# A change to a kernel

A Trainium2 kernel in Tile for eight cores. Each change is traced through the code before it is run; then its result is given, and at the end why.

## The inputs

From the reference program:

~~~python
D_MODEL = 1024
BATCH = 1
SEQ = 1024
DEPTH = 1
GRID_W = 64
CTX_LEN = 256
N_HEADS = 8
N_KV_HEADS = 2
HEAD_DIM = 128
Q_PER_KV = N_HEADS // N_KV_HEADS
ATTN_WIDTH = N_HEADS * HEAD_DIM
KV_WIDTH = N_KV_HEADS * HEAD_DIM
WINDOW = 128
BLOCK = 128
ROPE_THETA = 10000.0
D_RNN = D_MODEL
N_LRU_BLOCKS = 16
LRU_BLOCK = D_RNN // N_LRU_BLOCKS
LRU_C = 8.0
LRU_CONV_W = 4
LRU_CONV_LEFT = 2
N_DIRS = 2
D_FF = 3 * D_MODEL
FFN_CONV_W = 3
N_MOD = 6
EPS = 1e-6
NEG_INF = -1e30
IN_SPLITS = (D_RNN, D_RNN, ATTN_WIDTH, KV_WIDTH, KV_WIDTH, D_MODEL, D_MODEL)
D_IN = sum(IN_SPLITS)
kernel_name = 'hybrid_rglru_swa_convffn_prefix_dit'
_drawn_inputs = setup_float32
def setup_float32(seed: int = 0) -> dict:
    key = jax.random.key(0)
    ks = jax.random.split(key, 32)
    def nrm(k, shape, scale):
        return jax.random.normal(k, shape, jnp.float32) * scale
    u = jax.random.uniform(ks[14], (DEPTH, N_DIRS, D_RNN), jnp.float32, 0.9, 0.999)
    a0 = u ** (1.0 / LRU_C)
    return {
        'x': nrm(ks[0], (BATCH, SEQ, D_MODEL), 1.0),
        'c': nrm(ks[1], (BATCH, D_MODEL), 1.0),
        'ctx': nrm(ks[2], (BATCH, CTX_LEN, D_MODEL), 1.0),
        'c_ctx': nrm(ks[3], (D_MODEL,), 1.0),
        'w_mod': nrm(ks[4], (DEPTH, D_MODEL, N_MOD * D_MODEL), 0.5 * D_MODEL ** -0.5),
        'b_mod': nrm(ks[5], (DEPTH, N_MOD * D_MODEL), 0.02),
        'norm1_w': 1.0 + nrm(ks[6], (DEPTH, D_MODEL), 0.02),
        'w_in': nrm(ks[7], (DEPTH, D_MODEL, D_IN), D_MODEL ** -0.5),
        'lru_conv_w': nrm(ks[8], (DEPTH, LRU_CONV_W, D_RNN), LRU_CONV_W ** -0.5),
        'lru_conv_b': nrm(ks[9], (DEPTH, D_RNN), 0.02),
        'gate_a_w': nrm(ks[10], (DEPTH, N_DIRS, N_LRU_BLOCKS, LRU_BLOCK, LRU_BLOCK), LRU_BLOCK ** -0.5),
        'gate_a_b': nrm(ks[11], (DEPTH, N_DIRS, D_RNN), 0.02),
        'gate_x_w': nrm(ks[12], (DEPTH, N_DIRS, N_LRU_BLOCKS, LRU_BLOCK, LRU_BLOCK), LRU_BLOCK ** -0.5),
        'gate_x_b': nrm(ks[13], (DEPTH, N_DIRS, D_RNN), 0.02),
        'lru_lambda': jnp.log(a0) - jnp.log1p(-a0),
        'sink_logit': nrm(ks[15], (DEPTH, N_HEADS), 0.5),
        'w_o_rnn': nrm(ks[16], (DEPTH, D_RNN, D_MODEL), D_RNN ** -0.5),
        'w_o_attn': nrm(ks[17], (DEPTH, ATTN_WIDTH, D_MODEL), ATTN_WIDTH ** -0.5),
        'w_out': nrm(ks[18], (DEPTH, D_MODEL, D_MODEL), D_MODEL ** -0.5),
        'norm2_w': 1.0 + nrm(ks[19], (DEPTH, D_MODEL), 0.02),
        'w_up': nrm(ks[20], (DEPTH, D_MODEL, 2 * D_FF), D_MODEL ** -0.5),
        'ffn_conv_w': nrm(ks[21], (DEPTH, FFN_CONV_W, 2 * D_FF), FFN_CONV_W ** -0.5),
        'ffn_conv_b': nrm(ks[22], (DEPTH, 2 * D_FF), 0.02),
        'w_down': nrm(ks[23], (DEPTH, D_FF, D_MODEL), D_FF ** -0.5),
        'final_norm_w': 1.0 + nrm(ks[24], (D_MODEL,), 0.02),
    }
def setup_float32(seed=0):
    import zlib
    import numpy as np
    out = dict(_drawn_inputs(seed))
    spreads = {}
    factors = {'ctx': 2.918,
     'norm1_w': 6.571,
     'gate_a_b': 21.744,
     'gate_x_b': 8.0,
     'sink_logit': 8.0,
     'norm2_w': 8.0,
     'ffn_conv_b': 8.0,
     'final_norm_w': 8.028}
    for name, (base, spread) in spreads.items():
        noise = np.random.default_rng([zlib.crc32(name.encode()), seed]).standard_normal(out[name].shape)
        drawn = base * np.exp(spread * noise) if base else spread * noise
        out[name] = __import__('jax').numpy.asarray(drawn.astype(out[name].dtype))
    for name, factor in factors.items():
        out[name] = (out[name] * factor).astype(out[name].dtype)
    return out
def setup_inputs():
    return {k: jnp.asarray(v).astype(jnp.bfloat16) for k, v in setup_float32(0).items()}
~~~

## The kernel

This version passes the check below.

~~~python
import numpy as np
import concourse.bass as bass
from concourse import mybir
from concourse.libnrt import PhysicalAddress, get_dma_mask_from_physical, logical_to_physical_core_id
BF = mybir.dt.bfloat16
F32 = mybir.dt.float32
OP = mybir.AluOpType
AF = mybir.ActivationFunctionType
AX = mybir.AxisListType
CORES = ("core_a", "core_b", "hbm")
GROUPS = [list(range(8))]
NEG = -1e30
EPS = 1e-6
def input_shard_spec():
    return {
        "x": (None, CORES, None),
        "ctx": (None, CORES, None),
        "c": (None, CORES),
        "c_ctx": (CORES,),
        "w_mod": (None, CORES, None),
        "lru_conv_w": (None, None, CORES),
        "lru_conv_b": (None, CORES),
        "gate_a_w": (None, None, CORES, None, None),
        "gate_a_b": (None, None, CORES),
        "gate_x_w": (None, None, CORES, None, None),
        "gate_x_b": (None, None, CORES),
        "lru_lambda": (None, None, CORES),
        "sink_logit": (None, CORES),
    }
def _consts():
    ident = np.eye(128, dtype=np.float32)
    perm = np.zeros((128, 128), np.float32)
    for m in range(128):
        partner = m + 32 if (m // 32) % 2 == 0 else m - 32
        perm[partner, m] = 1.0
    i = np.arange(128)[:, None]
    j = np.arange(128)[None, :]
    mprev = np.where(j >= i, 0.0, NEG)
    mnext = np.where(j <= i, 0.0, NEG)
    inv = 10000.0 ** (-np.arange(0, 64, 2, dtype=np.float64) / 64.0)
    t = np.arange(1024)
    cos = np.zeros((128, 1024))
    sin = np.zeros((128, 1024))
    for p in range(128):
        pos = (t // 64) if p < 64 else (t % 64)
        ang = pos * inv[p % 32]
        cos[p] = np.cos(ang)
        sin[p] = np.sin(ang) * (1.0 if (p // 32) % 2 == 0 else -1.0)
    cs = np.zeros((2, 128, 64))
    for k, full in enumerate((cos, sin)):
        cs[k, 0:64, 0:16] = full[0:64, ::64]
        cs[k, 64:128] = full[64:128, 0:64]
    return np.concatenate([ident, perm, mprev, mnext, cs[0], cs[1], cos, sin], axis=1)
def _bc(ap, n):
    dims = [list(d) for d in ap.ap]
    return bass.AP(tensor=ap.tensor, offset=ap.offset, ap=[dims[0], [0, n]] + dims[1:])
def kernel(tc, ins, outs):
    nc = tc.nc
    from ml_dtypes import bfloat16
    cst_d = nc.inline_tensor(_consts().astype(bfloat16), name="cst")
    E = mybir.EngineType
    with (
        tc.sbuf_pool(name="base", bufs=1) as base,
        tc.psum_pool(name="ps", bufs=2) as ps,
        tc.manual_schedule(engines={E.PE, E.Activation, E.DVE, E.SP, E.Pool}),
    ):
        _body(tc, nc, ins, outs, cst_d, base, ps)
def _body(tc, nc, ins, outs, cst_d, base, ps):
    V, S, G, T = nc.vector, nc.scalar, nc.gpsimd, nc.tensor
    dma = nc.sync.dma_start
    sc_q = float(128 ** -0.5)
    SYNC = mybir.DependencyInfo(mybir.DependencyClass.Sync, mybir.DependencyReason.DATA)
    def after(d, inst):
        tc.add_manual_dep(d.ins, inst.ins.name, SYNC, reason="pace the load")
        return d
    def carve(ap):
        return ap.rearrange("p (a b) -> p a b", a=8)
    def mm(nm="mm"):
        return ps.tile([128, 512], F32, name=nm, tag="mm", bufs=4)
    def big(nm="S"):
        return ps.tile([128, 1024], F32, name=nm, tag="S", bufs=2)
    def send(cc, sem, d, s, **pat):
        inc = cc.remote_dma_broadcast_einops(d, s, remote_sem=cc.sems[sem], **pat)
        cc.wait_inc(cc.sems[sem], inc, acquire=[d])
    AG = dict(repeat="R p f -> S p R f")
    A2A = dict(rearrange="R p S f -> S p R f")
    cst = base.tile([128, 640], BF, name="cst_sb")
    rope = base.tile([128, 2, 1024], BF, name="rope")
    ident, perm = cst[:, 0:128], cst[:, 128:256]
    mprev, mnext = cst[:, 256:384], cst[:, 384:512]
    cosT, sinT = rope[:, 0], rope[:, 1]
    csO = base.tile([128, 2, 128], BF, name="csO")
    hxT = base.tile([128, 8, 1280], BF, name="hxT")
    xg_ = base.tile([128, 10240], BF, name="xg", tag="xg")
    xg = xg_[:, 0:8192].rearrange("p (j r f) -> p j r f", j=4, r=8)
    xgc = xg_[:, 8192:10240].rearrange("p (r f) -> p r f", r=8)
    xo = base.tile([128, 1024], BF, name="xo")
    xoT = base.tile([128, 8, 128], BF, name="xoT")
    w5 = base.tile([128, 5, 8, 128], BF, name="w5", tag="w5")
    wkv = base.tile([128, 8, 512], BF, name="wkv")
    wor = base.tile([128, 8, 1024], BF, name="wor", tag="wor")
    woa = base.tile([128, 8, 1024], BF, name="woa", tag="woa")
    wup = base.tile([128, 8, 2, 384], BF, name="wup")
    wmod2 = base.tile([128, 4096], BF, name="wmod2")
    fnA = base.tile([128, 512], BF, name="fnA")
    prA = base.tile([128, 56], F32, name="prA")
    prB = base.tile([128, 11], F32, name="prB")
    prC = base.tile([128, 32], F32, name="prC")
    mod1 = base.tile([128, 16, 2], F32, name="mod1")
    mod2 = base.tile([128, 32], F32, name="mod2")
    s1 = base.tile([128, 8, 2], F32, name="s1")
    s2 = base.tile([128, 8], F32, name="s2")
    g1h = base.tile([128, 8], F32, name="g1h")
    onesb = base.tile([128, 128], BF, name="onesb")
    onec = base.tile([128, 1], F32, name="onec")
    epsc = base.tile([128, 1], F32, name="epsc")
    dum = base.tile([128, 1], F32, name="dum")
    sinkb = base.tile([128, 1], BF, name="sinkb")
    c1 = base.tile([128, 2], F32, name="c1")
    nc1 = base.tile([128, 2], F32, name="nc1")
    gb_h = base.tile([128, 4], F32, name="gb_h")
    cdiag = base.tile([128, 4, 128], BF, name="cdiag")
    gw = base.tile([128, 4, 128], BF, name="gw")
    sh2b = base.tile([128, 8], BF, name="sh2b")
    prowB = base.tile([11, 128], BF, name="prowB")
    prowC = base.tile([32, 128], BF, name="prowC")
    p2s = base.tile([128, 32], F32, name="p2s")
    p2g = base.tile([128, 8, 32], F32, name="p2g")
    sil = base.tile([128, 2], BF, name="sil")
    negB = base.tile([128, 6], F32, name="negB")
    bup = base.tile([128, 6], F32, name="bup")
    early_cm = tc.sbuf_pool(name="early", bufs=1)
    early = early_cm.__enter__()
    cc2 = early.tile([128, 2], BF, name="cc2")
    wmod1 = early.tile([128, 2048], BF, name="wmod1")
    cx = early.tile([32, 1024], BF, name="cx")
    prowA = early.tile([56, 128], BF, name="prowA")
    w_in = ins["w_in"]
    dma(out=xo[:], in_=ins["x"][0])
    S.dma_start(out=cc2[:, 0:1], in_=ins["c"][:, :].rearrange("a b -> b a"))
    S.dma_start(out=cc2[:, 1:2], in_=ins["c_ctx"][:].unsqueeze(1))
    dma(out=cx[:], in_=ins["ctx"][0])
    dma(out=wmod1[:], in_=ins["w_mod"][0, :, 0:2048])
    dma(out=cst[:], in_=cst_d[:, 0:640])
    pid = nc.sync.partition_id()
    def load_w(slot, off):
        return dma(out=w5[:, slot], in_=w_in[0, :, bass.ds(off, 128)].rearrange("(k p) c -> p k c", p=128))
    load_w(0, pid * 128)
    dma(out=prowA[0:8, :], in_=ins["norm1_w"][0].rearrange("(k p) -> k p", p=128))
    dma(out=prowA[8:56, :], in_=ins["b_mod"][0].rearrange("(k p) -> k p", p=128))
    dma(out=prowB[0:4, :], in_=ins["lru_conv_w"][0])
    dma(out=prowB[4:5, :], in_=ins["lru_conv_b"][:, :])
    dma(out=prowB[5:7, :], in_=ins["gate_a_b"][0])
    dma(out=prowB[7:9, :], in_=ins["gate_x_b"][0])
    dma(out=prowB[9:11, :], in_=ins["lru_lambda"][0])
    V.memset(onec[:], 1.0)
    V.memset(epsc[:], EPS)
    V.memset(onesb[:], 1.0)
    G.memset(gw[:], 0.0)
    th = early.tile([128, 2], F32, name="th")
    junk = early.tile([128, 1024], BF, name="junk")
    junk2 = early.tile([32, 1024], BF, name="junk2")
    ssq = early.tile([128, 2], F32, name="ssq")
    rstd = early.tile([128, 2], F32, name="rstd")
    S.activation(dum[:], onec[:], AF.Exp)
    V.tensor_scalar(th[:], cc2[:], -80.0, None, OP.max)
    S.activation(th[:], th[:], AF.Exp, scale=-1.0)
    S.activation(dum[:], onec[:], AF.Sqrt)
    V.scalar_tensor_tensor(junk[:], xo[:], 1.0, xo[:], OP.mult, OP.mult, accum_out=ssq[:, 0:1])
    V.tensor_scalar(th[:], th[:], 1.0, None, OP.add)
    V.reciprocal(th[:], th[:])
    V.tensor_tensor(sil[:], th[:], cc2[:], OP.mult)
    S.activation(rstd[:, 0:1], ssq[:, 0:1], AF.Sqrt, scale=1.0 / 1024, bias=epsc[:])
    S.activation(junk2[:], cx[:], AF.Square, accum_out=ssq[0:32, 1:2])
    S.activation(rstd[0:32, 1:2], ssq[0:32, 1:2], AF.Sqrt, scale=1.0 / 1024, bias=epsc[0:32, :])
    pm1 = mm("pm1")
    for ct in range(16):
        T.matmul(pm1[:, 2 * ct:2 * ct + 2], wmod1[:, 128 * ct:128 * ct + 128], sil[:], start=True, stop=True)
    p1s = early.tile([128, 32], F32, name="p1s")
    p1g = early.tile([128, 8, 32], F32, name="p1g")
    dgx = early.tile([128, 128], BF, name="dgx")
    dgc = early.tile([32, 32], BF, name="dgc")
    V.reciprocal(rstd[:, 0:1], rstd[:, 0:1])
    V.tensor_scalar(dgx[:], ident, rstd[:, 0:1], None, OP.mult)
    V.tensor_copy(p1s[:], pm1[:, 0:32])
    front = tc.collective(replica_groups=GROUPS, shared_outs=[p1g[:], xg_[:]], sems=6)
    cc = front.__enter__()
    send(cc, 0, p1g[:], p1s[:], **AG)
    xs = early.tile([128, 8, 128], BF, name="xs")
    xsc = early.tile([128, 8, 32], BF, name="xsc")
    for j in range(4):
        p = mm("xt")
        for kk in range(2):
            k = 2 * j + kk
            T.matmul(p[:, 128 * kk:128 * kk + 128], xo[:, 128 * k:128 * k + 128], dgx[:], start=True, stop=True)
        dst = xs[:, 2 * j:2 * j + 2, :].rearrange("p k f -> p (k f)")
        if j % 2 == 0:
            V.tensor_copy(dst, p[:, 0:256])
        else:
            S.copy(dst, p[:, 0:256])
    V.reciprocal(rstd[0:32, 1:2], rstd[0:32, 1:2])
    V.tensor_scalar(dgc[:], ident[0:32, 0:32], rstd[0:32, 1:2], None, OP.mult)
    pxc = big("pxc")
    for k in range(8):
        T.matmul(pxc[:, 32 * k:32 * k + 32], cx[:, 128 * k:128 * k + 128], dgc[:], start=True, stop=True)
    S.copy(xsc[:].rearrange("p k f -> p (k f)"), pxc[:, 0:256])
    def send_x(j):
        send(cc, 1 + j, xg[:, j], xs[:, 2 * j:2 * j + 2, :].rearrange("p k f -> p (k f)"), **AG)
    send_x(0)
    send_x(1)
    send(cc, 5, xgc, xsc[:].rearrange("p k f -> p (k f)"), **AG)
    send_x(2)
    send_x(3)
    front.__exit__(None, None, None)
    def spread_table(k):
        small = cst[:, 512 + 64 * k:576 + 64 * k]
        lo, hi = small[0:64, 0:16], small[64:128, :]
        G.tensor_copy(rope[0:64, k, :].rearrange("p (a b) -> p a b", a=16),
                      bass.AP(tensor=lo.tensor, offset=lo.offset, ap=[list(lo.ap[0]), [1, 16], [0, 64]]))
        G.tensor_copy(rope[64:128, k, :].rearrange("p (a b) -> p a b", a=16),
                      bass.AP(tensor=hi.tensor, offset=hi.offset, ap=[list(hi.ap[0]), [0, 16], [1, 64]]))
    spread_table(0)
    spread_table(1)
    pt = mm("ptA")
    T.transpose(pt[:].bitcast(BF)[:, 0:56], prowA[:, :], ident[0:56, 0:56])
    V.tensor_copy(prA[:], pt[:].bitcast(BF)[:, 0:56])
    n1w, bmod, n2w = prA[:, 0:8], prA[:, 8:56], prC[:, 24:32]
    V.tensor_reduce(mod1[:].rearrange("p a b -> p (a b)"), p1g[:].rearrange("p r f -> p f r"), AX.X, OP.add)
    for j in range(2):
        V.tensor_tensor(mod1[:, :, j], mod1[:, :, j], bmod[:, 0:16], OP.add)
        es = V.scalar_tensor_tensor(s1[:, :, j], mod1[:, 8:16, j], 1.0, n1w, OP.add, OP.mult)
    after(load_w(2, pid * 128 + 1024), es)
    for h in range(2):
        dma(out=wkv[:, 4 * h:4 * h + 4, :],
            in_=w_in[0, 512 * h:512 * h + 512, 3072:3584].rearrange("(k p) c -> p k c", p=128))
    for g, nm in ((0, "gate_a_w"), (1, "gate_x_w")):
        for b in range(2):
            dma(out=gw[64 * b:64 * b + 64, g::2, 64 * b:64 * b + 64],
                in_=ins[nm][0, :, b].rearrange("d c e -> c d e"))
    load_w(1, pid * 128 + 2048)
    dma(out=csO[:], in_=cst_d[:, 640:2688].rearrange("p (a c) -> p a c", a=2)[:, :, bass.ds(pid * 128, 128)])
    load_w(3, pid * 128 + 3584)
    load_w(4, pid * 128 + 4608)
    for h in range(2):
        dma(out=wup[:, :, h, :],
            in_=ins["w_up"][0, :, bass.ds(pid * 384 + 3072 * h, 384)].rearrange("(k p) c -> p k c", p=128))
    for h in range(2):
        for w in range(3):
            fr = ins["ffn_conv_w"][0, w, bass.ds(pid * 384 + 3072 * h, 384)]
            o = 9 * h + 3 * w
            dma(out=prowC[o:o + 3, :], in_=fr.rearrange("(c p) -> c p", p=128))
        if h == 0:
            dma(out=prowC[24:32, :], in_=ins["norm2_w"][0].rearrange("(k p) -> k p", p=128))
        fb = ins["ffn_conv_b"][0, bass.ds(pid * 384 + 3072 * h, 384)]
        dma(out=prowC[18 + 3 * h:21 + 3 * h, :], in_=fb.rearrange("(c p) -> c p", p=128))
    dma(out=sinkb[:], in_=bass.AP(tensor=ins["sink_logit"], offset=0, ap=[[0, 128], [1, 1]]))
    px = mm("px")
    pxb = px[:].bitcast(BF)
    for k in range(8):
        T.transpose(pxb[:, 128 * k:128 * k + 128], xo[:, 128 * k:128 * k + 128], ident)
    S.copy(xoT[:].rearrange("p k q -> p (k q)"), pxb)
    ptB = mm("ptB")
    T.transpose(ptB[:].bitcast(BF)[:, 0:11], prowB[:, :], ident[0:11, 0:11])
    warm = mm("warm")
    for _ in range(2):
        T.matmul(warm[:], ident, cst[:, 0:512], start=True, stop=True)
    prx, prc = big("prx"), mm("prc")
    def mod_x(k):
        j, kk = k // 2, k % 2
        V.tensor_scalar(hxT[:, k, 0:1024].rearrange("p (r t) -> p r t", r=8), xg[:, j, :, 128 * kk:128 * kk + 128],
                        s1[:, k, 0:1], mod1[:, k, 0:1], OP.mult, OP.add)
        for c_ in range(2):
            T.matmul(prx[:, 512 * c_:512 * c_ + 512], w5[:, 0, k, :], hxT[:, k, 512 * c_:512 * c_ + 512],
                     start=(k == 0), stop=(k == 7))
    def mod_c(k, on_act=False):
        dst, src = hxT[:, k, 1024:1280].rearrange("p (r t) -> p r t", r=8), xgc[:, :, 32 * k:32 * k + 32]
        if on_act:
            S.activation(dst, src, AF.Identity, scale=s1[:, k, 1:2], bias=mod1[:, k, 1:2])
        else:
            V.tensor_scalar(dst, src, s1[:, k, 1:2], mod1[:, k, 1:2], OP.mult, OP.add)
        T.matmul(prc[:, 0:256], w5[:, 0, k, :], hxT[:, k, 1024:1280], start=(k == 0), stop=(k == 7))
    for k in range(4):
        mod_x(k)
    V.tensor_copy(prB[:], ptB[:].bitcast(BF)[:, 0:11])
    cvb = prB[:, 4:5]
    lam = prB[:, 9:11]
    t_a = early.tile([128, 2], F32, name="t_a")
    t_b = early.tile([128, 2], F32, name="t_b")
    V.tensor_scalar(t_a[:], lam, -1.0, None, OP.mult)
    V.tensor_tensor(t_b[:], t_a[:], lam, OP.max)
    S.activation(t_b[:], t_b[:], AF.Exp, scale=-1.0)
    S.activation(t_b[:], t_b[:], AF.Ln, bias=onec[:])
    S.activation(dum[:], onec[:], AF.Gelu_apprx_tanh)
    for d in range(2):
        V.tensor_scalar(gb_h[:, 2 * d:2 * d + 1], prB[:, 5 + d:6 + d], 0.5, None, OP.mult)
        V.tensor_scalar(gb_h[:, 2 * d + 1:2 * d + 2], prB[:, 7 + d:8 + d], 0.5, None, OP.mult)
    for k in range(4):
        G.tensor_scalar(cdiag[:, k, :], ident, prB[:, k:k + 1], None, OP.mult)
    for k in range(4):
        mod_c(k)
    for k in range(4, 6):
        mod_x(k)
    for k in range(4, 8):
        mod_c(k, k > 5)
    for k in range(6, 8):
        mod_x(k)
    hso = base.tile([128, 8, 160], BF, name="hso")
    for k in range(8):
        G.tensor_scalar(hso[:, k, 0:128], xs[:, k, :], s1[:, k, 0:1], mod1[:, k, 0:1], OP.mult, OP.add)
        G.tensor_scalar(hso[:, k, 128:160], xsc[:, k, :], s1[:, k, 1:2], mod1[:, k, 1:2], OP.mult, OP.add)
    V.scalar_tensor_tensor(t_a[:], t_a[:], 0.0, t_b[:], OP.max, OP.add)
    V.tensor_scalar(c1[:], t_a[:], 4.0, None, OP.mult)
    V.tensor_scalar(nc1[:], t_a[:], -4.0, None, OP.mult)
    early_cm.__exit__(None, None, None)
    mid_cm = tc.sbuf_pool(name="mid", bufs=1, reuse_waits="tile")
    mid = mid_cm.__enter__()
    rxp = mid.tile([128, 1286], BF, name="rxp", tag="rxp")
    for lo, hi in ((0, 2), (258, 261), (1285, 1286)):
        V.memset(rxp[:, lo:hi], 0.0)
    V.tensor_copy(rxp[:, 2:258], prc[:, 0:256])
    V.tensor_copy(rxp[:, 261:773], prx[:, 0:512])
    S.copy(rxp[:, 773:1285], prx[:, 512:1024])
    CH = ((0, 512), (512, 512), (1024, 256))
    xc = mid.tile([128, 1536], BF, name="xc")
    qc = mid.tile([128, 1024], BF, name="qc")
    gl = mid.tile([128, 1024], BF, name="gl")
    qss = []
    def q_chunk(c_):
        if not qss:
            qss.append(mid.tile([128, 1286], BF, name="qs", tag="rxp"))
        qs = qss[0]
        sl = slice(512 * c_, 512 * c_ + 512)
        p = mm("pq")
        for k in range(8):
            T.matmul(p[:], w5[:, 1, k, :], hxT[:, k, sl], start=(k == 0), stop=(k == 7))
        return p
    def q_trig(c_, p):
        qs = qss[0]
        sl = slice(512 * c_, 512 * c_ + 512)
        V.tensor_tensor(qc[:, sl], p[:], cosT[:, sl], OP.mult)
        V.tensor_tensor(qs[:, sl], p[:], sinT[:, sl], OP.mult)
    def rg_chunk(c_):
        sl = slice(512 * c_, 512 * c_ + 512)
        p = mm("rg")
        for k in range(8):
            T.matmul(p[:], w5[:, 2, k, :], hxT[:, k, sl], start=(k == 0), stop=(k == 7))
        S.activation(gl[:, sl], p[:], AF.Gelu_apprx_tanh)
    def conv1d(lo, n):
        o = 0 if lo == 1024 else 259 + lo
        p = mm("cv")
        for k in range(4):
            T.matmul(p[:, 0:n], cdiag[:, k, :], rxp[:, o + k:o + k + n], start=(k == 0), stop=(k == 3))
        if lo == 1024:
            S.activation(xc[:, 0:256], p[:, 0:256], AF.Identity, bias=cvb)
            V.tensor_copy(xc[:, 1280:1536], xc[:, 0:256])
        else:
            V.tensor_scalar(xc[:, 256 + lo:256 + lo + n], p[:, 0:n], cvb, None, OP.add)
    rr = [None, None]
    ii = [None, None]
    aa = [None, None]
    tt = [None, None]
    ss = [None, None]
    def gate(d, g):
        xo_ = 256 * d
        if g == 0:
            rr[d] = dst = mid.tile([128, 1280], F32, name=f"r{d}", tag=f"r{d}")
        else:
            ii[d] = dst = mid.tile([128, 1280], BF, name=f"i{d}")
        pa, pb = big("gS"), mm("gm")
        for c_ in range(2):
            T.matmul(pa[:, 512 * c_:512 * c_ + 512], gw[:, 2 * d + g, :], xc[:, xo_ + 512 * c_:xo_ + 512 * c_ + 512],
                     start=True, stop=True)
        T.matmul(pb[:, 0:256], gw[:, 2 * d + g, :], xc[:, xo_ + 1024:xo_ + 1280], start=True, stop=True)
        bias = gb_h[:, 2 * d + g:2 * d + g + 1]
        S.activation(dst[:, 0:1024], pa[:], AF.Tanh, scale=0.5, bias=bias)
        S.activation(dst[:, 1024:1280], pb[:, 0:256], AF.Tanh, scale=0.5, bias=bias)
    def decay(d):
        aa[d] = mid.tile([128, 1280], F32, name=f"a{d}")
        tt[d] = mid.tile([128, 1280], BF, name=f"t{d}")
        S.activation(aa[d][:], rr[d][:], AF.Exp, scale=nc1[:, d:d + 1], bias=nc1[:, d:d + 1])
        S.activation(tt[d][:], rr[d][:], AF.Tanh, scale=c1[:, d:d + 1], bias=c1[:, d:d + 1])
    def inject_sq(d):
        ss[d] = mid.tile([128, 1280], BF, name=f"s{d}")
        (V, G)[d].tensor_tensor(ss[d][:], aa[d][:], aa[d][:], OP.mult)
    def inject(d):
        V.tensor_scalar(ss[d][:], ss[d][:], 1.0, None, OP.add)
        return V.tensor_tensor(ss[d][:], ss[d][:], tt[d][:], OP.mult)
    xis = [None, None]
    def gated_mult(d):
        xis[d] = mid.tile([128, 1280], BF, name=f"xi{d}", tag="xi")
        G.tensor_tensor(xis[d][:], ii[d][:], xc[:, 256 * d:256 * d + 1280], OP.mult)
    def gated_add(d):
        G.tensor_tensor(ii[d][:], xis[d][:], xc[:, 256 * d:256 * d + 1280], OP.add)
    def load_sq(w, nm, h):
        return dma(out=w[:, 4 * h:4 * h + 4, :],
                   in_=ins[nm][0, 512 * h:512 * h + 512, :].rearrange("(k p) c -> p k c", p=128))
    rg_chunk(0)
    conv1d(*CH[2])
    conv1d(*CH[0])
    conv1d(*CH[1])
    gate(0, 0)
    gate(0, 1)
    gated_mult(0)
    gated_add(0)
    rg_chunk(1)
    gate(1, 0)
    gate(1, 1)
    S.activation(dum[:], onec[:], AF.Exp)
    pkk, pvv = mm("pkk"), mm("pvv")
    for hd in range(2):
        for k in range(8):
            T.matmul(pkk[:, 160 * hd:160 * hd + 160], wkv[:, k, 128 * hd:128 * hd + 128], hso[:, k, :],
                     start=(k == 0), stop=(k == 7))
    for k in range(8):
        T.matmul(pvv[:, 0:256], hso[:, k, 0:128], wkv[:, k, 256:512], start=(k == 0), stop=(k == 7))
    for hd in range(2):
        for k in range(8):
            T.matmul(pvv[:, 256 + 32 * hd:288 + 32 * hd], wkv[:, k, 256 + 128 * hd:384 + 128 * hd], hso[:, k, 128:160],
                     start=(k == 0), stop=(k == 7))
    kvt = mid.tile([128, 2, 320], BF, name="kvt")
    kc_ = mid.tile([128, 2, 2, 128], BF, name="kc_")
    V.tensor_copy(kvt[:, :, 0:160], pkk[:, 0:320].rearrange("p (h f) -> p h f", h=2))
    for hd in range(2):
        for a_ in range(2):
            V.tensor_tensor(kc_[:, a_, hd, :], kvt[:, hd, 0:128], csO[:, a_, :], OP.mult)
    pk = mm("pk")
    for hd in range(2):
        T.matmul(pk[:, 128 * hd:128 * hd + 128], ident, kc_[:, 0, hd, :], start=True, stop=False)
        T.matmul(pk[:, 128 * hd:128 * hd + 128], perm, kc_[:, 1, hd, :], start=False, stop=True)
    V.tensor_copy(kvt[:, :, 160:288], pvv[:, 0:256].rearrange("p (h f) -> p h f", h=2))
    V.tensor_copy(kvt[:, :, 288:320], pvv[:, 256:320].rearrange("p (h f) -> p h f", h=2))
    V.tensor_copy(kvt[:, :, 0:128], pk[:, 0:256].rearrange("p (a b) -> p a b", a=2))
    kvs = mid.tile([128, 8, 320], BF, name="kvs", tag="kvs")
    for hd in range(2):
        ekv = V.tensor_copy(kvs[:, 4 * hd:4 * hd + 4, :], _bc(kvt[:, hd, :], 4))
    kvr = mid.tile([128, 8, 320], BF, name="kvr")
    land = base.tile([128, 8, 512], BF, name="land", tag="wkv")
    land = land[:].rearrange("p a b -> p (a b)")
    gabT = land[:, 0:2048].rearrange("p (s g f) -> p s g f", s=8, g=2)
    yrT = carve(land[:, 2048:3072])
    yaT = carve(land[:, 3072:4096])
    middle = tc.collective(replica_groups=GROUPS, shared_outs=[kvr[:], p2g[:], land], sems=5)
    cc = middle.__enter__()
    send(cc, 0, kvr[:], kvs[:], **A2A)
    after(dma(out=wmod2[:], in_=ins["w_mod"][0, :, 2048:6144]), ekv)
    load_sq(wor, "w_o_rnn", 0)
    qT = mid.tile([128, 1024], BF, name="qT")
    vct = mid.tile([128, 8, 32], BF, name="vct")
    decay(0)
    gated_mult(1)
    inject_sq(0)
    q_trig(0, q_chunk(0))
    inject(0)
    decay(1)
    pq1 = q_chunk(1)
    inject_sq(1)
    gated_add(1)
    V.tensor_copy(vct[:], kvr[:, :, 288:320])
    load_sq(wor, "w_o_rnn", 1)
    vv = mid.tile([128, 2, 128], BF, name="vv")
    def q_rope(c_):
        sl = slice(512 * c_, 512 * c_ + 512)
        p = mm("qr")
        T.matmul(p[:], ident, qc[:, sl], start=True, stop=False)
        T.matmul(p[:], perm, qss[0][:, sl], start=False, stop=True)
        S.activation(qT[:, sl], p[:], AF.Copy, scale=sc_q)
    def v_tokens():
        pv = mm("pv")
        pvb = pv[:].bitcast(BF)
        for t in range(2):
            T.transpose(pvb[:, 128 * t:128 * t + 128], vct[:, 4 * t:4 * t + 4, :].rearrange("p a b -> p (a b)"), ident)
        S.copy(vv[:].rearrange("p a b -> p (a b)"), pvb[:, 0:256])
    load_sq(woa, "w_o_attn", 0)
    wout_ = base.tile([128, 10240], BF, name="wout", tag="xg")
    wout = wout_[:, 0:8192].rearrange("p (k c) -> p k c", k=8)
    gg = [None, None]
    hs = []
    ww = []
    def weigh(d, eng):
        gg[d] = mid.tile([128, 1280], BF, name=f"g{d}", tag=f"s{d}")
        eng.tensor_tensor(gg[d][:], ii[d][:], ww[d][:], OP.mult)
    def scan(d, half):
        g_ = gg[d]
        if half == 0:
            hs.append(mid.tile([128, 1280], BF, name=f"h{d}", tag=f"i{d}"))
        h = hs[d]
        sl = slice(640 * half, 640 * half + 640) if d == 0 else slice(1279 - 640 * half, 639 if half == 0 else None, -1)
        init = 0.0 if half == 0 else (h[:, 639:640] if d == 0 else h[:, 640:641])
        V.tensor_tensor_scan(h[:, sl], aa[d][:, sl], g_[:, sl], init, OP.mult, OP.add)
    def rnn_out():
        yr = mid.tile([128, 1024], BF, name="yr")
        G.tensor_tensor(yr[:], hs[0][:, 256:1280], hs[1][:, 0:1024], OP.add)
        ey_ = G.tensor_tensor(yr[:], yr[:], gl[:], OP.mult)
        send(cc, 2, yrT, yr[:].rearrange("p (s f) -> p s f", s=8), **A2A)
        return ey_
    ya = mid.tile([128, 8, 320], BF, name="ya", tag="kvs")[:].rearrange("p a b -> p (a b)")
    gab = mid.tile([128, 1280], F32, name="gab", tag="r0")[:].bitcast(BF)[:, 0:2048].rearrange("p (s g f) -> p s g f", s=8, g=2)
    st_ = {}
    def blocks(b):
        return [x for x in (b - 1, b, b + 1) if 0 <= x < 8]
    def scores(b):
        blks = blocks(b)
        nl = 128 * len(blks)
        lo = 512 - nl
        sp = big("sp")
        q = qT[:, 128 * b:128 * b + 128]
        masks = ([(lo, mprev)] if b > 0 else []) + ([(384, mnext)] if b < 7 else [])
        T.matmul(sp[:, lo:512], q, kvr[:, blks[0]:blks[-1] + 1, 0:128], start=True, stop=False)
        for mi, (mo, mk) in enumerate(masks):
            T.matmul(sp[:, mo:mo + 128], ident, mk, start=False, stop=(mi == len(masks) - 1))
        T.matmul(sp[:, 512:768], q, kvr[:, :, 128:160], start=True, stop=True)
        T.matmul(sp[:, 768:769], onesb[0:1, :], sinkb[0:1, :], start=True, stop=True)
        nm = mid.tile([128, 1], F32, name="nm", bufs=3)
        den = mid.tile([128, 1], F32, name="den", bufs=3)
        P = mid.tile([128, 642], BF, name="P", bufs=3)
        n = 769 - lo
        V.tensor_reduce(nm[:], sp[:, lo:769], AX.X, OP.max, negate=True)
        S.activation(P[:, 0:n], sp[:, lo:769], AF.Exp, bias=nm[:], accum_out=den[:])
        st_[b] = [P, den, n - 1, None]
    def normalise(b):
        P, den, n, _ = st_[b]
        V.reciprocal(den[:], den[:])
        V.tensor_scalar(P[:, 0:n], P[:, 0:n], den[:], None, OP.mult)
    def transposes(b):
        P, den, n, _ = st_[b]
        pt_ = mm("pT")
        pt = pt_[:].bitcast(BF)
        for x in range(n // 128):
            T.transpose(pt[:, 128 * x:128 * x + 128], P[:, 128 * x:128 * x + 128], ident)
        PT = mid.tile([128, 640], BF, name="PT", bufs=2)
        if b in (0, 1, 3, 5, 7):
            V.tensor_copy(PT[:, 0:n], pt[:, 0:n])
        else:
            S.copy(PT[:, 0:n], pt[:, 0:n])
        st_[b][3] = PT
    def output(b, cols=()):
        P, den, n, PT = st_.pop(b)
        po = mm("po")
        tiles = blocks(b) + [8, 9]
        for x, tl in enumerate(tiles):
            T.matmul(po[:, 0:128], kvr[:, tl, 160:288] if tl < 8 else vv[:, tl - 8, :], PT[:, 128 * x:128 * x + 128], start=(x == 0), stop=(x == len(tiles) - 1))
        for j, col in enumerate(cols):
            h, c_ = col // 3, col % 3
            for k in range(8):
                T.matmul(po[:, 128 + j:129 + j], wup[:, k, h, 128 * c_:128 * c_ + 128], sh2b[:, k:k + 1], start=(k == 0), stop=(k == 7))
            S.activation(negB[:, col:col + 1], po[:, 128 + j:129 + j], AF.Copy, scale=-1.0)
        return S.copy(ya[:, 128 * b:128 * b + 128], po[:, 0:128])
    gps = {}
    def gate_mm(i, ks=range(8)):
        gi, c_ = i // 2, i % 2
        if 0 in ks:
            gps[i] = mm("ga")
        p = gps[i]
        for k in ks:
            T.matmul(p[:], w5[:, 3 + gi, k, :], hxT[:, k, 512 * c_:512 * c_ + 512], start=(k == 0), stop=(k == 7))
    def gate_act(i):
        gi, c_ = i // 2, i % 2
        S.activation(gab[:, 4 * c_:4 * c_ + 4, gi, :], gps[i][:].rearrange("p (s f) -> p s f", s=4), AF.Tanh, scale=0.5)
    def merge_part(p, w, src, gq, c_, o=None):
        ct = 4 * gq + c_
        o = 128 * c_ if o is None else o
        for k in range(8):
            T.matmul(p[:, o:o + 128], w[:, k, 128 * ct:128 * ct + 128], src[:, k, :], start=(k == 0), stop=(k == 7))
    sh2, g2 = mod2[:, 8:16], mod2[:, 24:32]
    def conv_params():
        pc = mm("pc")
        pcb = pc[:].bitcast(BF)
        T.transpose(pcb[:, 0:32], prowC[:, :], ident[0:32, 0:32])
        V.tensor_copy(prC[:], pcb[:, 0:32])
    def up_shift():
        taps = prC[:, 0:18].rearrange("p (h w c) -> p h w c", h=2, w=3)
        bq = bup[:].rearrange("p (h c) -> p h c", h=2)
        G.tensor_tensor(bq, taps[:, :, 0, :], taps[:, :, 1, :], OP.add)
        G.tensor_tensor(bq, bq, taps[:, :, 2, :], OP.add)
        G.tensor_tensor(bup[:], bup[:], negB[:], OP.mult)
        G.tensor_tensor(bup[:], prC[:, 18:24], bup[:], OP.subtract)
    def root(d):
        w_ = mid.tile([128, 1280], BF, name=f"w{d}", tag=f"t{d}")
        S.activation(w_[:], ss[d][:], AF.Sqrt, scale=0.25)
        ww.append(w_)
    def mod_partial():
        pm2 = mm("pm2")
        for ct in range(32):
            T.matmul(pm2[:, ct:ct + 1], wmod2[:, 128 * ct:128 * ct + 128], sil[:, 0:1], start=True, stop=True)
        ep = V.tensor_copy(p2s[:], pm2[:, 0:32])
        send(cc, 1, p2g[:], p2s[:], **AG)
        after(load_sq(woa, "w_o_attn", 1), ep)
        for h in range(2):
            load_sq(wout, "w_out", h)
    def mod_total():
        G.tensor_tensor(p2g[:, 0:4, :], p2g[:, 0:4, :], p2g[:, 4:8, :], OP.add)
        G.tensor_tensor(p2g[:, 0:2, :], p2g[:, 0:2, :], p2g[:, 2:4, :], OP.add)
        G.tensor_tensor(mod2[:], p2g[:, 0, :], p2g[:, 1, :], OP.add)
        G.tensor_tensor(mod2[:], mod2[:], bmod[:, 16:48], OP.add)
        G.tensor_copy(sh2b[:], sh2)
        G.tensor_scalar(g1h[:], mod2[:, 0:8], 0.5, None, OP.mult)
        G.tensor_scalar(s2[:], mod2[:, 16:24], 1.0, None, OP.add)
        G.tensor_tensor(s2[:], s2[:], n2w, OP.mult)
    gate_mm(0)
    q_rope(0)
    scores(0)
    scores(1)
    q_trig(1, pq1)
    v_tokens()
    gate_mm(1)
    conv_params()
    gate_act(0)
    S.activation(dum[:], onec[:], AF.Sqrt)
    normalise(0)
    normalise(1)
    transposes(0)
    inject(1)
    output(0)
    root(0)
    transposes(1)
    root(1)
    S.activation(dum[:], onec[:], AF.Exp)
    output(1)
    scores(2)
    weigh(0, V)
    mod_partial()
    scores(3)
    gate_act(1)
    scan(0, 0)
    q_rope(1)
    normalise(2)
    transposes(2)
    gate_mm(2)
    mod_total()
    scan(0, 1)
    scores(4)
    output(2, (0,))
    normalise(3)
    weigh(1, V)
    transposes(3)
    gate_act(2)
    scores(5)
    gate_mm(3, range(4))
    scan(1, 0)
    output(3, (1,))
    normalise(4)
    transposes(4)
    scores(6)
    gate_mm(3, range(4, 8))
    scan(1, 1)
    ey = rnn_out()
    output(4, (2,))
    normalise(5)
    scores(7)
    transposes(5)
    gate_act(3)
    send(cc, 3, gabT.rearrange("p s g f -> p s (g f)"), gab.rearrange("p s g f -> p s (g f)"), **A2A)
    output(5, (3,))
    normalise(6)
    transposes(6)
    output(6, (4, 5))
    normalise(7)
    transposes(7)
    ey = output(7)
    send(cc, 4, yaT, carve(ya[:, 0:1024]), **A2A)
    up_shift()
    pRs = [mm("mg"), mm("mg")]
    for gq in range(2):
        for c_ in range(4):
            merge_part(pRs[gq], wor, yrT, gq, c_)
    middle.__exit__(None, None, None)
    w_down = ins["w_down"][0].rearrange("(r c p) d -> c p r d", r=8, c=3)
    wd = [base.tile([128, 8, 1024], BF, name="wd0", tag="wor")]
    def load_wd(c, h):
        return dma(out=wd[c][:, 4 * h:4 * h + 4, :], in_=w_down[c][:, 4 * h:4 * h + 4, :])
    after(load_wd(0, 0), ey)
    m12 = mid.tile([128, 1280], F32, name="m12", tag="r1")[:].bitcast(BF)
    m1 = m12[:, 0:1024].rearrange("p (a b) -> p a b", a=8)
    m2 = m12[:, 1024:2048].rearrange("p (a b) -> p a b", a=8)
    def merge_gate(dst, gi, p, o, c0, n):
        sl = slice(c0, c0 + n)
        return V.scalar_tensor_tensor(dst[:, sl, :], gabT[:, sl, gi, :], 1.0,
                                      p[:, o:o + 128 * n].rearrange("p (s f) -> p s f", s=n), OP.add, OP.mult)
    for gq in range(2):
        merge_gate(m1, 0, pRs[gq], 0, 4 * gq, 4)
    for c0, n in ((0, 4), (4, 2), (6, 2)):
        p = mm("mg")
        for c_ in range(n):
            merge_part(p, woa, yaT, 0, c0 + c_, o=128 * c_)
        em = merge_gate(m2, 1, p, 0, c0, n)
        V.tensor_tensor(m1[:, c0:c0 + n, :], m1[:, c0:c0 + n, :], m2[:, c0:c0 + n, :], OP.add)
    fn_src = bass.AP(tensor=ins["final_norm_w"], offset=0, ap=[[512, 2], [0, 64], [1, 512]])
    after(dma(out=fnA[:], in_=fn_src), em)
    x2T = base.tile([128, 8, 128], F32, name="x2T")
    x2q = carve(mid.tile([128, 1280], BF, name="x2q", tag="t1")[:, 0:1024])
    S.activation(dum[:], onec[:], AF.Sqrt)
    psq = big("psq")
    h2 = carve(mid.tile([128, 1280], BF, name="h2", tag="t0")[:, 0:1024])
    h2g_ = base.tile([128, 8, 1280], BF, name="h2g", tag="hxT")
    h2g = h2g_[:].rearrange("p k t -> p (k t)")[:, 0:8192].rearrange("p (k t) -> p k t", k=8)
    rs2 = mid.tile([128, 128], F32, name="rs2")
    rsg = base.tile([128, 4096], BF, name="rsg", tag="wmod2")[:, 0:2048].bitcast(F32)
    def square_sum(ct):
        T.matmul(psq[:, 0:128], onesb[:], x2q[:, ct, :], start=(ct == 0), stop=(ct == 7))
    with tc.collective(replica_groups=GROUPS, shared_outs=[h2g, rsg], sems=5) as cc:
        pws = [mm("wo") for _ in range(2)]
        def wo_mm(ct, ks):
            for k in ks:
                T.matmul(pws[ct][:, 0:128], wout[:, k, 128 * ct:128 * ct + 128], m1[:, k, :], start=(k == 0), stop=(k == 7))
        wo_mm(0, range(6))
        wo_mm(1, range(6))
        for ct in range(8):
            if ct > 1:
                pws.append(mm("wo"))
                wo_mm(ct, range(8))
            else:
                wo_mm(ct, (6, 7))
            p = pws[ct]
            V.scalar_tensor_tensor(x2T[:, ct, :], p[:, 0:128], g1h[:, ct:ct + 1], xoT[:, ct, :], OP.mult, OP.add)
            S.activation(h2[:, ct, :], x2T[:, ct, :], AF.Copy, scale=s2[:, ct:ct + 1])
            V.tensor_tensor(x2q[:, ct, :], x2T[:, ct, :], x2T[:, ct, :], OP.mult)
            if ct > 1:
                square_sum(ct - 2)
            if ct % 2 == 1:
                j = ct // 2
                send(cc, j, h2g[:, 2 * j:2 * j + 2, :].rearrange("p k (r t) -> p k r t", r=8), h2[:, 2 * j:2 * j + 2, :],
                     repeat="R p k t -> S p k R t")
        square_sum(6)
        square_sum(7)
        S.activation(rs2[:], psq[:, 0:128], AF.Sqrt, scale=1.0 / 1024, bias=epsc[:])
        erec = V.reciprocal(rs2[:], rs2[:])
        send(cc, 4, carve(rsg), rs2[:], **AG)
    S.activation(dum[:], onec[:], AF.Gelu_apprx_tanh)
    mid_cm.__exit__(None, None, None)
    late_cm = tc.sbuf_pool(name="late", bufs=1, reuse_waits="tile")
    late = late_cm.__enter__()
    hh = late.tile([128, 3, 1024], BF, name="hh")
    wd.append(base.tile([128, 8, 1024], BF, name="wd1", tag="woa"))
    wd.append(base.tile([128, 10240], BF, name="wd2", tag="xg")[:, 0:8192].rearrange("p (k c) -> p k c", k=8))
    hhT = base.tile([128, 5, 8, 128], BF, name="hhT", tag="w5")
    og_t = late.tile([128, 8192], BF, name="og")
    og = og_t[:]
    tail = tc.collective(replica_groups=GROUPS, shared_outs=[hhT[:], og_t[:]], sems=5)
    cc = tail.__enter__()
    def exchange(c):
        send(cc, c, hhT[:, c], hh[:, c, :].rearrange("p (s t) -> p s t", s=8), **A2A)
    def up(unit, chunks, ks):
        c_, h = unit
        for k in ks:
            for tk in range(2):
                T.matmul(chunks[tk], wup[:, k, h, 128 * c_:128 * c_ + 128], h2g[:, k, 512 * tk:512 * tk + 512],
                         start=(k == 0), stop=(k == 7))
    def taps_of(unit):
        c_, h = unit
        w = [prC[:, 9 * h + 3 * i + c_:9 * h + 3 * i + c_ + 1] for i in range(3)]
        return w, bup[:, 3 * h + c_:3 * h + c_ + 1], negB[:, 3 * h + c_:3 * h + c_ + 1]
    def scaled(unit):
        t_ = late.tile([128, 1026], F32, name="t_", bufs=3)
        nb_ = taps_of(unit)[2]
        V.tensor_copy(t_[:, 0:1026:1025], bass.AP(tensor=nb_.tensor, offset=nb_.offset, ap=[list(nb_.ap[0]), [0, 2]]))
        return t_
    tts = {}
    def rescale(n_, part_):
        if n_ not in tts:
            tts[n_] = scaled(seq[n_])
            us[n_] = late.tile([128, 1024], F32, name="u", bufs=4)
        t_, u = tts[n_], us[n_]
        w, bc, _ = taps_of(seq[n_])
        lo, n, p = part_
        e = V.tensor_tensor(t_[:, lo + 1:lo + n + 1], p, rsg[:, lo:lo + n], OP.mult)
        S.activation(u[:, lo:lo + n], t_[:, lo + 1:lo + n + 1], AF.Identity, scale=w[1], bias=bc)
        return e
    us = {}
    def tap(n_, i, lo, hi):
        t_, u = tts[n_], us[n_]
        w = taps_of(seq[n_])[0]
        V.scalar_tensor_tensor(u[:, lo:hi], t_[:, lo + i:hi + i], w[i], u[:, lo:hi], OP.mult, OP.add)
    def side_tap(n_):
        t_, u = tts[n_], us[n_]
        w = taps_of(seq[n_])[0]
        u2 = late.tile([128, 1024], F32, name="u2", bufs=2)
        S.activation(u2[:], t_[:, 2:1026], AF.Copy, scale=w[2])
        G.tensor_tensor(u[:], u[:], u2[:], OP.add)
    gas = {}
    def gelu(n_, lo=0, hi=1024):
        if lo == 0:
            gas[n_] = late.tile([128, 1024], BF, name="ga", bufs=2)
        S.activation(gas[n_][:, lo:hi], us[n_][:, lo:hi], AF.Gelu_apprx_tanh)
    def wide_unit():
        p = big("pu")
        return [p[:, 0:512], p[:, 512:1024]], [(0, 1024, p[:])]
    def split_unit():
        pa, pb = mm("pua"), mm("pub")
        return [pa[:], pb[:]], [(0, 512, pa[:]), (512, 512, pb[:])]
    def up_half(n_, tk):
        c_, h = seq[n_]
        for k in range(8):
            T.matmul(units[n_][0][tk], wup[:, k, h, 128 * c_:128 * c_ + 128], h2g[:, k, 512 * tk:512 * tk + 512],
                     start=(k == 0), stop=(k == 7))
    seq = [(0, 0), (0, 1), (1, 0), (1, 1), (2, 0), (2, 1)]
    units = [wide_unit(), wide_unit()]
    for j in range(4):
        for n_ in range(2):
            up(seq[n_], units[n_][0], (2 * j, 2 * j + 1))
    for c, h in ((0, 1), (1, 0), (1, 1), (2, 0), (2, 1)):
        after(load_wd(c, h), erec)
    for n_ in range(2, 6):
        units.append(split_unit())
    for n_ in (2, 3):
        for tk in range(2):
            up_half(n_, tk)
    rescale(0, units[0][1][0])
    rescale(1, units[1][1][0])
    tap(0, 0, 0, 1024)
    side_tap(0)
    for v in units[2][1]:
        rescale(2, v)
    tap(1, 0, 0, 1024)
    side_tap(1)
    gelu(0)
    tap(2, 0, 0, 1024)
    side_tap(2)
    up_half(4, 0)
    G.tensor_tensor(hh[:, 0, :], gas[0][:], us[1][:], OP.mult)
    exchange(0)
    for v in units[3][1]:
        rescale(3, v)
    tap(3, 0, 0, 1024)
    side_tap(3)
    up_half(5, 0)
    up_half(4, 1)
    up_half(5, 1)
    MID = 511
    rescale(4, units[4][1][0])
    rescale(5, units[5][1][0])
    gelu(2)
    G.tensor_tensor(hh[:, 1, :], gas[2][:], us[3][:], OP.mult)
    exchange(1)
    tap(4, 0, 0, 512)
    tap(4, 2, 0, MID)
    gelu(4, 0, MID)
    tap(5, 0, 0, 512)
    rescale(4, units[4][1][1])
    tap(5, 2, 0, MID)
    G.tensor_tensor(hh[:, 2, 0:MID], gas[4][:, 0:MID], us[5][:, 0:MID], OP.mult)
    tap(4, 0, 512, 1024)
    rescale(5, units[5][1][1])
    tap(4, 2, MID, 1024)
    gelu(4, MID, 1024)
    tap(5, 0, 512, 1024)
    tap(5, 2, MID, 1024)
    V.tensor_tensor(hh[:, 2, MID:1024], gas[4][:, MID:1024], us[5][:, MID:1024], OP.mult)
    exchange(2)
    S.activation(dum[:], onec[:], AF.Sqrt)
    PIECES = ((0, 64), (64, 64))
    acc0 = big("acc0")
    acc = [[(0, 4, acc0[:, 0:512]), (4, 4, acc0[:, 512:1024])],
           [(0, 4, mm("acc1a")), (4, 2, mm("acc1b")), (6, 2, big("acc1c"))]]
    def piece(t, off, n):
        return t[:, 64 * off:64 * (off + n)].rearrange("p (s f) -> p s f", s=8)
    def down(c, pi, dts=range(8)):
        off, n = PIECES[pi]
        for d0, nd, a_ in acc[pi]:
            for dt in range(d0, d0 + nd):
                if dt not in dts:
                    continue
                o = n * (dt - d0)
                for r in range(8):
                    T.matmul(a_[:, o:o + n], wd[c][:, r, 128 * dt:128 * dt + 128], hhT[:, c, r, off:off + n],
                             start=(c == 0 and r == 0 and dt == d0), stop=(c == 2 and r == 7 and dt == d0 + nd - 1))
    x3s, sqs, pms, fss, ots = {}, {}, {}, {}, {}
    def residual(pi, grp):
        off, n = PIECES[pi]
        if grp == 0:
            x3s[pi] = late.tile([128, 8, n], BF, name=f"x3_{off}")
            sqs[pi] = late.tile([128, 8, 128 // n, n], BF, name=f"sq_{off}")
        x3, sq = x3s[pi], sqs[pi]
        d0, nd, a_ = acc[pi][grp]
        ds_ = slice(d0, d0 + nd)
        y3_ = late.tile([128, 4, n], F32, name="y3", bufs=2)
        y3 = y3_[:, 0:nd]
        g2c = g2[:, ds_]
        V.tensor_tensor(y3, a_[:, 0:nd * n].rearrange("p (d t) -> p d t", d=nd),
                        bass.AP(tensor=g2c.tensor, offset=g2c.offset, ap=[list(g2c.ap[0]), [1, nd], [0, n]]), OP.mult)
        V.tensor_tensor(x3[:, ds_, :], y3, x2T[:, ds_, off:off + n], OP.add)
        xd = x3[:, ds_, :]
        S.activation(sq[:, ds_], bass.AP(tensor=xd.tensor, offset=xd.offset,
                                         ap=[list(xd.ap[0]), [n, nd], [0, 128 // n], [1, n]]), AF.Square)
    def stats(pi):
        off, n = PIECES[pi]
        x3, sq = x3s[pi], sqs[pi]
        nq = 128 // n
        pt_ = mm("po3")
        pt = pt_[:].bitcast(BF)
        dq = 8 // nq
        for d in range(8):
            g, j = d // dq, d % dq
            T.transpose(pt[g * n:(g + 1) * n, 128 * j:128 * j + 128], x3[:, d, :], ident)
        pms[pi] = pm = late.tile([128, 8 * n], F32, name="pm")
        V.tensor_tensor(pm[:], pt[:, 0:8 * n], fnA[:], OP.mult)
        pf = mm("pf")
        for d in range(8):
            T.matmul(pf[:, 0:1], sq[:, d].rearrange("p a b -> p (a b)"), onesb[:, 0:1], start=(d == 0), stop=(d == 7))
        fss[pi] = fs = late.tile([128, 1], F32, name=f"fs_{off}")
        S.activation(fs[:], pf[:, 0:1], AF.Sqrt, scale=1.0 / 1024, bias=epsc[:])
    def deliver(cc, pi):
        off, n = PIECES[pi]
        w = 8 * n
        fs = fss[pi]
        ots[pi] = ot = late.tile([128, w], BF, name=f"ot_{off}")
        V.reciprocal(fs[:], fs[:])
        V.tensor_scalar(ot[:], pms[pi][:], fs[:], None, OP.mult)
        og_ = piece(og, off, n)
        for arm in tc.SwitchCoreId([mybir.EngineType.Pool]):
            me = arm.logical % 8
            root = arm.logical - me
            dst = PhysicalAddress.from_phys(logical_to_physical_core_id(root, arm.node_id_4), node_id=arm.node_id_4)
            mask = get_dma_mask_from_physical(arm.pa.phys, dst.phys)
            if me != 0:
                cc.remote_dma(og_[:, me, :], ot[:], remote_sem=cc.sems[3 + pi], pid=dst.pnc, routing_id=dst.rid,
                              dma_engine_mask=mask)
            if me == 0:
                count = 0
                for r in range(1, 8):
                    src = PhysicalAddress.from_phys(logical_to_physical_core_id(root + r, arm.node_id_4),
                                                    node_id=arm.node_id_4)
                    count += bin(get_dma_mask_from_physical(src.phys, dst.phys)).count("1")
                cc.wait_inc(cc.sems[3 + pi], count, acquire=[og_])
    down(0, 0)
    down(0, 1)
    down(1, 0)
    down(2, 0)
    residual(0, 0)
    residual(0, 1)
    down(1, 1)
    stats(0)
    deliver(cc, 0)
    for grp, (d0, nd, _) in enumerate(acc[1]):
        down(2, 1, range(d0, d0 + nd))
        residual(1, grp)
    stats(1)
    deliver(cc, 1)
    tail.__exit__(None, None, None)
    with tc.If(pid == 0):
        o4 = outs[0][0].rearrange("(r q) d -> q r d", q=128)
        def store(pi, own):
            off, n = PIECES[pi]
            w = 8 * n
            for g in range(128 // n):
                dst = o4[off:off + n, :, w * g:w * g + w]
                if own:
                    dma(out=dst[:, 0, :], in_=ots[pi][n * g:n * g + n, :])
                else:
                    dma(out=dst[:, 1:8, :], in_=piece(og, off, n)[n * g:n * g + n, 1:8, :])
        store(0, True)
        store(0, False)
        store(1, True)
        store(1, False)
    late_cm.__exit__(None, None, None)
~~~

## The check

Each version is built for the chip and then run in the instruction-level simulator with its race detector on. The run must end, and the outputs must be finite and agree with the reference within bounds. A version can fail by a data race, a semaphore race, a deadlock, NaN or inf, wrong values, a read of memory that it has not written, or a refusal by the build. The simulator fills memory that was never written with NaN and refuses most reads of bytes that still belong to an earlier tile. Tile gives a tile its slot at its first write; tiles of one tag take their slots in the order in which the code first writes them, while other ready work may be reordered; a deadlock over slots is found when the kernel is built.

## Change 1, to the kernel above

~~~diff
--- before.py
+++ after.py
@@ -374,10 +374,11 @@
         bias = gb_h[:, 2 * d + g:2 * d + g + 1]
         S.activation(dst[:, 0:1024], pa[:], AF.Tanh, scale=0.5, bias=bias)
         S.activation(dst[:, 1024:1280], pb[:, 0:256], AF.Tanh, scale=0.5, bias=bias)
-    def decay(d):
+    def decay_a(d):
         aa[d] = mid.tile([128, 1280], F32, name=f"a{d}")
+        S.activation(aa[d][:], rr[d][:], AF.Exp, scale=nc1[:, d:d + 1], bias=nc1[:, d:d + 1])
+    def decay_t(d):
         tt[d] = mid.tile([128, 1280], BF, name=f"t{d}")
-        S.activation(aa[d][:], rr[d][:], AF.Exp, scale=nc1[:, d:d + 1], bias=nc1[:, d:d + 1])
         S.activation(tt[d][:], rr[d][:], AF.Tanh, scale=c1[:, d:d + 1], bias=c1[:, d:d + 1])
     def inject_sq(d):
         ss[d] = mid.tile([128, 1280], BF, name=f"s{d}")
@@ -446,16 +447,15 @@
     load_sq(wor, "w_o_rnn", 0)
     qT = mid.tile([128, 1024], BF, name="qT")
     vct = mid.tile([128, 8, 32], BF, name="vct")
-    decay(0)
+    decay_a(0)
+    decay_t(0)
     gated_mult(1)
+    q_trig(0, q_chunk(0))
     inject_sq(0)
-    q_trig(0, q_chunk(0))
-    inject(0)
-    decay(1)
+    decay_a(1)
     pq1 = q_chunk(1)
     inject_sq(1)
     gated_add(1)
-    V.tensor_copy(vct[:], kvr[:, :, 288:320])
     load_sq(wor, "w_o_rnn", 1)
     vv = mid.tile([128, 2, 128], BF, name="vv")
     def q_rope(c_):
@@ -469,7 +469,7 @@
         pvb = pv[:].bitcast(BF)
         for t in range(2):
             T.transpose(pvb[:, 128 * t:128 * t + 128], vct[:, 4 * t:4 * t + 4, :].rearrange("p a b -> p (a b)"), ident)
-        S.copy(vv[:].rearrange("p a b -> p (a b)"), pvb[:, 0:256])
+        V.tensor_copy(vv[:].rearrange("p a b -> p (a b)"), pvb[:, 0:256])
     load_sq(woa, "w_o_attn", 0)
     wout_ = base.tile([128, 10240], BF, name="wout", tag="xg")
     wout = wout_[:, 0:8192].rearrange("p (k c) -> p k c", k=8)
@@ -596,67 +596,74 @@
         G.tensor_scalar(g1h[:], mod2[:, 0:8], 0.5, None, OP.mult)
         G.tensor_scalar(s2[:], mod2[:, 16:24], 1.0, None, OP.add)
         G.tensor_tensor(s2[:], s2[:], n2w, OP.mult)
-    gate_mm(0)
     q_rope(0)
+    gate_mm(0, range(4))
+    V.tensor_copy(vct[:], kvr[:, :, 288:320])
     scores(0)
+    gate_mm(0, range(4, 8))
     scores(1)
+    v_tokens()
+    inject(0)
+    gate_mm(1, range(4))
+    normalise(0)
+    scores(2)
+    transposes(0)
+    decay_t(1)
     q_trig(1, pq1)
-    v_tokens()
-    gate_mm(1)
-    conv_params()
+    normalise(1)
     gate_act(0)
+    output(0)
+    transposes(1)
+    gate_mm(1, range(4, 8))
+    q_rope(1)
+    normalise(2)
     S.activation(dum[:], onec[:], AF.Sqrt)
-    normalise(0)
-    normalise(1)
-    transposes(0)
+    root(0)
     inject(1)
-    output(0)
-    root(0)
-    transposes(1)
+    output(1)
+    gate_mm(2, range(4))
+    transposes(2)
     root(1)
     S.activation(dum[:], onec[:], AF.Exp)
-    output(1)
-    scores(2)
+    gate_mm(2, range(4, 8))
+    output(2)
+    scores(3)
     weigh(0, V)
+    gate_act(1)
+    conv_params()
     mod_partial()
-    scores(3)
-    gate_act(1)
+    scores(4)
+    gate_act(2)
+    normalise(3)
+    transposes(3)
+    gate_mm(3, range(2))
     scan(0, 0)
-    q_rope(1)
-    normalise(2)
-    transposes(2)
-    gate_mm(2)
     mod_total()
-    scan(0, 1)
-    scores(4)
-    output(2, (0,))
-    normalise(3)
-    weigh(1, V)
-    transposes(3)
-    gate_act(2)
+    output(3)
     scores(5)
-    gate_mm(3, range(4))
-    scan(1, 0)
-    output(3, (1,))
     normalise(4)
     transposes(4)
+    gate_mm(3, range(2, 5))
+    scan(0, 1)
+    output(4, (0,))
     scores(6)
-    gate_mm(3, range(4, 8))
+    normalise(5)
+    weigh(1, V)
+    transposes(5)
+    gate_mm(3, range(5, 8))
+    gate_act(3)
+    scan(1, 0)
+    output(5, (1, 2))
+    scores(7)
+    normalise(6)
+    transposes(6)
+    output(6, (3, 4))
+    normalise(7)
+    transposes(7)
     scan(1, 1)
     ey = rnn_out()
-    output(4, (2,))
-    normalise(5)
-    scores(7)
-    transposes(5)
-    gate_act(3)
     send(cc, 3, gabT.rearrange("p s g f -> p s (g f)"), gab.rearrange("p s g f -> p s (g f)"), **A2A)
-    output(5, (3,))
-    normalise(6)
-    transposes(6)
-    output(6, (4, 5))
-    normalise(7)
-    transposes(7)
-    ey = output(7)
+    ey = output(7, (5,))
     send(cc, 4, yaT, carve(ya[:, 0:1024]), **A2A)
     up_shift()
     pRs = [mm("mg"), mm("mg")]
~~~

### Trace

1. The diff, in order.
 - Hunk 1: `decay(d)` splits into `decay_a` (writes `aa[d]`, reads `rr[d]`) and `decay_t` (writes `tt[d]`, tag default per name, reads `rr[d]`).
 - Hunk 2: calls both for d=0, puts `q_trig(0, ...)` before `inject_sq(0)`, drops `inject(0)` here, calls only `decay_a(1)`, and drops the `vct` copy here.
 - Hunk 3: `vv` is copied from PSUM by VectorE instead of ScalarE.
 - Hunk 4: reorders the whole attention/scan section. Gate matmuls are split by `ks`, `scores(2)` comes earlier, and negB columns move to outputs 4 to 7. Among the tags it touches are `mm` (4 slots), `S` (2), `P`/`nm`/`den` (3), `PT` (2), r0, r1, t0, t1, s0, s1, i0, i1, kvs.

2. Does each `rr`/`tt` read come after its write, and before the slot passes on? `rr[0]` is read by `decay_a(0)` and `decay_t(0)`. Its slot goes to `gab`, first written by `gate_act(0)`, which is later. `rr[1]` is read by `decay_t(1)`, and its heir `m12` is written after the middle collective. `tt[1]` is written in `decay_t(1)`, read in `inject(1)`, and replaced by `w1` in `root(1)`. The order in the text is decay_t(1), inject(1), root(1). For d=0 it is decay_t(0), inject(0), root(0). The order holds for both directions.

3. Tags s and i. `gg[0]` (tag s0) is written by `weigh(0, V)`, after `root(0)` read `ss[0]`. `gg[1]` is written by `weigh(1, V)`, after `root(1)`. `h0` takes i0 at `scan(0, 0)`, after `weigh(0)` read `ii[0]`. `h1` takes i1 at `scan(1, 0)`, after `weigh(1)`. `ww` is appended as root(0), root(1) and `hs` as scan(0,0), scan(1,0), so indices 0 and 1 still name the right directions. `inject_sq(1)` on GpSimd follows `decay_a(1)`. Nothing is crossed.

4. `mm` slots, counted live from first write to last read in program order.
 - `pq1` is written: {pq1}. `q_rope(0)` adds qr and ScalarE frees it.
 - `gate_mm(0, range(4))`: {pq1, ga0}. `v_tokens`: {pq1, ga0, pv}, and pv is freed by the new VectorE copy.
 - `gate_mm(1, range(4))`: {pq1, ga0, ga1}. `transposes(0)`: {pq1, ga0, ga1, pT}, four of four.
 - The pT reader is the VectorE `PT` copy for b=0, which waits for nothing later. Then `q_trig(1, pq1)` frees pq1 and `gate_act(0)` frees ga0.

5. Does strict rotation turn step 4 into a cycle? Counting from pq1 the order is pq1, qr, ga0, pv, ga1. With rotation ga1 would need pq1's slot, whose reader `q_trig(1)` stands on VectorE behind the `PT` copy that needs TensorE to get past ga1. That would be a cycle. The old text decides it. There, ga1, pc, pT0, po0, pT1 came in a row with `gate_act(1)` after `output(1)`. Rotation would have made pT1 wait for `gate_act(1)`, which sits on ScalarE behind output(1)'s copy, and that copy needs pT1. That version passes, so a slot is taken from those free. Here qr's and pv's slots are free when ga1 and pT0 need them.

6. The rest of the `mm` count. output(0): {ga1, po}. transposes(1): {ga1, pT}. q_rope(1): {ga1, qr}. output(1): {ga1, po}. gate_mm(2, ...) with transposes(2): {ga1, ga2, pT}. output(2): {ga1, ga2, po}. gate_act(1) frees ga1. conv_params and mod_partial: {ga2, one}. gate_act(2) frees ga2. From gate_mm(3, range(2)) to gate_act(3): {ga3, one}. The later `pRs` pair adds two. The peak is four.

7. Split accumulation. `gate_mm(0, range(4))` opens with `start=(k == 0)` and ends with k=7 in the second call; `gps[i]` is made only when 0 is in `ks`. For gate 3 the ranges are 0-1, 2-4, 5-7, eight in all. Between the halves TensorE starts groups in other tiles, hence other banks. The Trainium skill's PSUM page says `first_mm` clears bits only in its own bank and written quadrants, so the open sum survives.

8. `S`, `P` and `PT`. `scores(2)` now comes with P0 and P1 still live, making three of three. Its `sp` takes sp0's place after exp(0). `scores(3)` writes P3 after transposes(0) to (2). `scores(4)` leaves {P3, P4}. scores(5) follows transposes(3), and so on, two at most. `PT`: transposes(1) after output(0), transposes(2) after output(1). At most one is live at once.

9. Data for scores and outputs. scores(0) to (3) read `qT[:, 0:512]`, made by `q_rope(0)`. scores(4) follows `q_rope(1)`, which follows `q_trig(1)`. `vct` is copied from `kvr` before `v_tokens`, and `vv` is ready before `output(0)`. The VectorE copy reads bf16 PSUM at a bank start and writes SBUF, which the skill's PSUM page permits for VectorE reads. Each block still gets normalise, transposes, output in that order.

10. Are negB and sh2b complete? `conv_params()` precedes `mod_total()`, which uses `n2w`. `mod_total()` precedes `output(4, (0,))`, so `sh2b` is written first. Columns: 0; 1, 2; 3, 4; 5. All six are written before `up_shift()`. Two columns in one po were already used as (4, 5), and their groups close one after another.

11. Sends. The order is still 0, 1, 2, 3, 4 on the same semaphores with the same buffers. `gab` is complete: gate_act 0, 1, 2, 3 all precede send 3. `yr` needs scan(1,1), which precedes `rnn_out()`. `ya` needs outputs 0 to 7, and `output(7, (5,))` still returns the ScalarE copy for `ey`. `p2g` is read only in `mod_total`, after send 1's wait. Can a core wait for a later send? GpSimd's work ahead of send 1 (gated_mult, inject_sq, gated_add) depends on local data only.

12. Weighing. No new tile or operand shape appears, and every moved read follows its writer in the text. The riskiest new access is `transposes(0)` taking the fourth `mm` slot while pq1, ga0 and ga1 are held. It is closed by `V.tensor_copy(vv[:]...)`, which frees pv earlier on VectorE. The forecast is a pass; what doubt remains lies in slot handling at that peak.

Verdict before the run: it passes the check (chance of passing: 90 in 100).

### Result

The version passed the check.

## Why change 1 passed

A near version read memory that it had not written, or went out of bounds:

~~~text
concourse.bass_interp.WorkerFailure: Worker process crashed during simulation: 1 (exit code 1), 3 (exit code 1), 4 (exit code 1), 5 (exit code 1), 8 (exit code 1)
Worker 1 raised RuntimeError: Attempt to read data for sbuf tensor prC_118 (id: 22) accessed memory that's uninitialized
(The other workers' errors are in this exception's `raised`, and on stderr.)
~~~

From that version to this one:

~~~diff
--- before.py
+++ after.py
@@ -631,4 +631,5 @@
     weigh(0, V)
     gate_act(1)
+    conv_params()
     mod_partial()
     scores(4)
@@ -663,5 +664,4 @@
     ey = rnn_out()
     send(cc, 3, gabT.rearrange("p s g f -> p s (g f)"), gab.rearrange("p s g f -> p s (g f)"), **A2A)
-    conv_params()
     ey = output(7, (5,))
     send(cc, 4, yaT, carve(ya[:, 0:1024]), **A2A)
~~~

`conv_params()` is the one call whose place differs between the two versions. Its `V.tensor_copy(prC[:], pcb[:, 0:32])` is the only write of `prC`, and `n2w` is `prC[:, 24:32]`. `mod_total()` reads that slice on GpSimd in `G.tensor_tensor(s2[:], s2[:], n2w, OP.mult)`. A read's dependency on a write is traced only against a write earlier in the text, so the copy has to be issued before `mod_total()`. In the passing version `conv_params()` stands just ahead of `mod_partial()`, and `mod_total()` follows after `scan(0, 0)`.

The near version kept the call after `send(cc, 3, ...)`, behind `rnn_out()` and long after `mod_total()`. Its run stopped with "sbuf tensor prC_118 (id: 22) accessed memory that's uninitialized". The message names the tensor and not the instruction. By the code the reader is the `n2w` product: it is the only read of `prC` ahead of the call, since `up_shift()`, the other user of `prC` before the middle exchange ends, still followed the call, and `taps_of()` is used only later. The rule that decides the case, no read of unwritten bytes, comes from the check and the message; the order comes from the code.

The kernel before the change was protected by the same order: `conv_params()` stood before `gate_act(0)`, far ahead of `mod_total()`.

The other moved reads also follow their writers: `decay_t(1)`, `inject(1)`, `root(1)`; and `q_trig(1, pq1)`, `q_rope(1)`, `scores(4)`.

On a chip. No chip run of this version is shown, and a pass in the simulator leaves that open.

The trace in hindsight. The forecast was right. Step 10 decided it: it places `conv_params()` before `mod_total()`, "which uses `n2w`", which is the point where the near version failed. 

Recounted: step 4's `mm` peak is `pq1`, ga0, ga1 and pT, four of four; step 7's ranges for gate 3 give 2 + 3 + 3 = 8; step 8's three `P` tiles at `scores(2)` fit `bufs=3`; step 10's columns number 1 + 2 + 2 + 1 = 6.

Step 12 ranked the slot peak as the riskiest access, while the near run failed on `prC`. The pass settles the doubt left over slot handling at that peak. Step 5 inferred slot choice from the passing kernel, as the builder's allocation is not printed.

To carry over. When a helper that fills a parameter tile is moved in a reordered schedule, trace every alias of that tile, such as `n2w` for `prC[:, 24:32]`, to its first read inside other helpers and check that the filling call comes earlier in the text.
